# A change to a kernel

A Trainium2 kernel in raw Bass. Each change is traced through the code before it is run; then its result is given, and at the end why.

## The inputs

From the reference program:

~~~python
D_MODEL = 1024
BATCH = 1
SEQ = 512
DEPTH = 2
CHUNK = 64
Q_BLOCK = 128
PLE_DIM = 256
EPS = 1e-6
NEG_INF = -1e30
SGU_WIDTH = 512
SGU_GROUPS = 4
SGU_GROUP_DIM = SGU_WIDTH // SGU_GROUPS
SGU_BLOCK = 128
POOL_WINDOWS = (2, 4, 8, 16)
POOL_WIDTH = 512
POOL_GROUPS = len(POOL_WINDOWS)
POOL_GROUP_DIM = POOL_WIDTH // POOL_GROUPS
MLA_HEADS = 4
MLA_NOPE = 128
MLA_ROPE = 64
MLA_QK = MLA_NOPE + MLA_ROPE
MLA_V = 128
MLA_WIDTH = MLA_HEADS * MLA_V
MLA_Q_RANK = 256
MLA_KV_RANK = 128
ROPE_THETA = 10000.0
SB_HEADS = 4
SB_HEAD_DIM = 128
SB_WIDTH = SB_HEADS * SB_HEAD_DIM
N_BRANCH = 4
IN_SIZES = (SGU_WIDTH, SGU_WIDTH, SGU_WIDTH,
            POOL_WIDTH, POOL_WIDTH,
            MLA_Q_RANK, MLA_KV_RANK, MLA_ROPE, MLA_WIDTH,
            SB_WIDTH, SB_WIDTH, SB_WIDTH, SB_WIDTH,
            N_BRANCH * D_MODEL)
N_IN = sum(IN_SIZES)
kernel_name = 'hybrid_gated_parallel_streaming_block'
~~~

The reference program's inputs, by name, type and shape:

~~~text
x: float32 [1, 512, 1024]
p: float32 [2, 1, 512, 256]
positions: int32 [1, 512]
norm_g: float32 [2, 1024]
w_in: float32 [2, 1024, 9664]
ln_v_g: float32 [2, 512]
ln_v_b: float32 [2, 512]
sgu_w: float32 [2, 4, 128, 128]
sgu_b: float32 [2, 4, 128]
w_a_out: float32 [2, 512, 1024]
pool_w: float32 [2, 4, 128, 128]
pool_scale: float32 [2, 512]
w_b_out: float32 [2, 512, 1024]
cq_norm_g: float32 [2, 256]
w_uq: float32 [2, 256, 768]
ckv_norm_g: float32 [2, 128]
w_ukv: float32 [2, 128, 1024]
q_norm_g: float32 [2, 192]
k_norm_g: float32 [2, 192]
w_c_out: float32 [2, 512, 1024]
w_d_out: float32 [2, 512, 1024]
w_o: float32 [2, 1024, 1024]
w_ple: float32 [2, 256, 1024]
ple_norm_g: float32 [2, 1024]
w_ple_gate: float32 [2, 1024, 1024]
~~~

## The kernel

This version passes the check below. Parts that the changes do not touch are left out, as marked.

~~~python
from contextlib import ExitStack
import numpy as np
import concourse.bass as bass
from concourse import mybir
F32 = mybir.dt.float32
# ... lines 6 to 11 stand in the diff
P = 128
D_MODEL, SEQ, DEPTH = 1024, 512, 2
KD = D_MODEL // P
TB = SEQ // P
G = 4
PLE = 256
ROPE = 64
HALF = ROPE // 2
QK = P + ROPE
EPS = 1e-6
NEG = -1e30
Q_SCALE_C = QK ** -0.5
# ... lines 24 to 27 left out
PAIR = 2
# ... lines 29 to 35 left out
def chunk_order():
    names = [f"lat{i}" for i in range(4)] + [f"av{i}" for i in range(4)] + [f"bx{i}" for i in (3, 2, 1, 0)]
    names += ["bz0", "vp", "bz1", "bz2", "mix", "bz3"]
    for p in range(G // PAIR):
        d = 4 * p
        names += [f"kq{p}", f"gb{d}", f"yb{2 * p}", f"gb{d + 1}", f"gb{d + 2}", f"yb{2 * p + 1}", f"gb{d + 3}",
# ... lines 42 to 74 left out
BZ_BANKS, K_BANK, POOL_BANKS = (7, 4, 6, 5), (6, 4), (1, 0, 6, 5)
# ... lines 76 to 82 left out
def after(n):
    assert n >= 0
    return n + 1
# ... lines 86 to 91 left out
def build(nc, x_in, p_in, pos_in, w_in, par_in, rows_in, const_in, out):
    ctx = ExitStack()
    with ctx:
        def sb(name, shape, dt=F32):
            return ctx.enter_context(nc.sbuf_tensor(name, shape, dt))
# ... lines 97 to 106 left out
        ident = sb("ident", [P, P])
# ... lines 108 to 127 left out
        def plan(start, stop, *items):
            made, o = [], int(start * K)
            for name, shape, dt in items:
                made.append(at(name, o, [P, *shape], dt))
                o += -(-int(np.prod(shape)) * 4 // 32) * 32
            assert o <= stop * K <= ARENA, (items, o)
            return made
# ... lines 135 to 138 left out
        xb, trail_a, trail_b = plan(0, 13, ("xb", [G, WIN], F32), ("trail_a", [WIN], F32), ("trail_b", [WIN], F32))
        n_sq, n_acc, on_diag = plan(24, 32, ("n_sq", [2, SEQ], F32), ("n_acc", [SEQ], F32), ("on_diag", [SEQ], F32))
        n_hi, n_lo = plan(24, 28, ("n_hi", [SEQ], F32R), ("n_lo", [SEQ], F32R))
        cqn_hi, cqn_lo, ckvn_hi, ckvn_lo = plan(
            24, 36, ("cqn_hi", [2, SEQ], F32R), ("cqn_lo", [2, SEQ], F32R), ("ckvn_hi", [SEQ], F32R),
            ("ckvn_lo", [SEQ], F32R))
        vn_hi, vn_lo, rows, mix_off, ln_t = plan(
            36, 58, ("vn_hi", [TB, SEQ], F32R), ("vn_lo", [TB, SEQ], F32R), ("rows", [SEQ], F32),
            ("mix_off", [G, P], F32), ("ln_t", [P], F32))
        lat_t, krs, r_b, n_t, xh = plan(
            58, 79, ("lat_t", [TB, 3 * P], F32), ("krs", [TB, 2, HALF], F32), ("r_b", [SEQ], F32),
            ("n_t", [2, SEQ], F32), ("xh", [TB, SEQ], F32))
        (lat_sq,) = plan(71, 77, ("lat_sq", [TB, 3 * P], F32))
        hi_3, lo_3, hi_2 = plan(65, 71, *[(n, [SEQ], F32R) for n in ("pool_hi3", "pool_lo3", "pool_hi2")])
        lo_2, hi_1 = plan(79, 83, *[(n, [SEQ], F32R) for n in ("pool_lo2", "pool_hi1")])
        lo_1, hi_0, lo_0 = plan(58, 64, *[(n, [SEQ], F32R) for n in ("pool_lo1", "pool_hi0", "pool_lo0")])
        pool_hi, pool_lo = (hi_0, hi_1, hi_2, hi_3), (lo_0, lo_1, lo_2, lo_3)
        (krr,) = plan(83, 84, ("krr", [TB, 2, HALF], F32))
        pos_i, pos_f, freq = plan(22, 23, ("pos_i", [TB], I32), ("pos_f", [TB], F32), ("freq", [G + 1], F32))
        ang, turns, freq_b = plan(22.5, 24, ("ang", [TB, HALF], F32), ("turns", [TB, HALF], F32), ("freq_b", [P], F32))
        (freq_row,) = plan(21.5, 22, ("freq_row", [HALF], F32))
        (c_st,) = plan(16, 20, ("c_st", [CONSTS], F32))
        (merged,) = plan(0, 16, ("merged", [KD, SEQ], F32))
        (mix_t,) = plan(16, 24, ("mix_t", [G, SEQ], F32))
        kn_hi, kn_lo, qn_hi, qn_lo, kr_hi, kr_lo, qr_hi, qr_lo = plan(
            36, 60, *[(n, [PAIR, SEQ], F32R) for n in ("kn_hi", "kn_lo", "qn_hi", "qn_lo")],
# ... lines 165 to 172 stand in the diff
        (q_swap,) = plan(81, 83, ("q_swap", [TB, PAIR, 2, HALF], F32))
        (k_swap,) = plan(13, 14, ("k_swap", [TB, 2, HALF], F32))
        d_hi, d_lo = plan(24, 40, ("d_hi", [WIDE], F32R), ("d_lo", [WIDE], F32R))
        dq_hi, dq_lo, dk_hi, dk_lo, z_s, sp, s_hi, s_lo, sz_a, sz_d = plan(
            40, 72, *[(n, [SEQ], F32R) for n in ("dq_hi", "dq_lo", "dk_hi", "dk_lo")],
            ("z_s", [TRI], F32), ("sp", [TRI], F32), ("s_hi", [TRI], F32R), ("s_lo", [TRI], F32R),
            *[(n, [SEQ], F32) for n in ("sz_a", "sz_d")])
        (past,) = plan(72, 77, ("past", [TRI], F32))
        m_hi, m_lo = plan(40, 72, ("m_hi", [KD, SEQ], F32R), ("m_lo", [KD, SEQ], F32R))
        (m_part,) = plan(72, 76, ("m_part", [2, SEQ], F32))
        (th,) = plan(77, 85, ("th", [4, SEQ], F32))
        (e,) = plan(0, 16, ("e", [KD, SEQ], F32))
        p_raw, p_hi = plan(16, 24, ("p_raw", [2, SEQ], F32), ("p_hi", [2, SEQ], F32R))
        (p_lo,) = plan(32, 36, ("p_lo", [2, SEQ], F32R))
        o_acc, o_sq, o_r, o_t = plan(72, 84, ("o_acc", [SEQ], F32), ("o_sq", [2, SEQ], F32), ("o_r", [SEQ], F32),
                                     ("o_t", [2, SEQ], F32))
        o_hi, o_lo = plan(80, 84, ("o_hi", [SEQ], F32R), ("o_lo", [SEQ], F32R))
        ps = ctx.enter_context(nc.psum_tensor("ps", [P, 8 * 512], F32))
        def bank(b, n=512):
            return ps[:, b * 512:b * 512 + n]
        def banks(b, n, width):
            return ps[:, b * 512:(b + n) * 512].rearrange("p (b c) -> p b c", b=n)[:, :, 0:width]
        def sem(name):
            return ctx.enter_context(nc.semaphore(name))
        def sems(names):
            return [sem(n) for n in names.split()]
        x_loaded = [sem(f"x_loaded{d}") for d in range(KD)]
        pos_loaded, par_loaded, const_loaded, rows_loaded, p_loaded, out_stored = sems(
            "pos_loaded par_loaded const_loaded rows_loaded p_loaded out_stored")
        first_hi_made, first_lo_made, last_half = sems("first_hi_made first_lo_made last_half")
        raw_loaded = [sem(f"raw_loaded{s}") for s in range(RING)]
        slot_done = [sem(f"slot_done{s}") for s in range(RING)]
        w_hi_made, w_lo_made, mix_lo_made, mix_hi_kept = sems("w_hi_made w_lo_made mix_lo_made mix_hi_kept")
        dve_step, act_step = sems("dve_step act_step")
        ones_made, consts_made, rope_args, rope_sines, freq_made, freq_ready, freq_taken = sems(
            "ones_made consts_made rope_args rope_sines freq_made freq_ready freq_taken")
        hx_hi_made, hx_made, n_squared, n_summed, n_split, n_total, n_root = sems(
            "hx_hi_made hx_made n_squared n_summed n_split n_total n_root")
        gain_diag, gain_ready, gain_taken, h_scaled, h_hi_made, h_made = sems(
            "gain_diag gain_ready gain_taken h_scaled h_hi_made h_made")
        lat_squared, lat_var, lat_root, lat_scaled, lat_taken, lat_ready, lat_hi_made, lat_made = sems(
            "lat_squared lat_var lat_root lat_scaled lat_taken lat_ready lat_hi_made lat_made")
        ln_var, ln_root, ln_taken, vn_hi_made, ln_made, wsum_ready, off_made = sems(
            "ln_var ln_root ln_taken vn_hi_made ln_made wsum_ready off_made")
        bx_copied, trail_made, v_ready, v_hi_made, v_made = sems("bx_copied trail_made v_ready v_hi_made v_made")
        pool_hi_made, pool_made, p_ready, pooled, bz_tanh, b_made, b_hi_made, act_b_made = sems(
            "pool_hi_made pool_made p_ready pooled bz_tanh b_made b_hi_made act_b_made")
# ... lines 220 to 226 stand in the diff
        dv_hi_made, dv_made, dq_made, dk_hi_made, dk_made = sems("dv_hi_made dv_made dq_made dk_hi_made dk_made")
        z_ready, z_masked, z_log, past_made, a_exp, at_ready, a_made, a_split, od_ready, od_gated, od_hi_made, act_d_made = sems(
            "z_ready z_masked z_log past_made a_exp at_ready a_made a_split od_ready od_gated od_hi_made act_d_made")
        az_tanh, az_taken, a_gated, a_hi_made, act_a_made, dz_tanh, dz_taken = sems(
            "az_tanh az_taken a_gated a_hi_made act_a_made dz_tanh dz_taken")
        g_tanh, y_ready, y_taken, m_done = sems("g_tanh y_ready y_taken m_done")
        x_moved, ple_hx_made, o_squared, o_summed, o_split, o_total, o_root, o_inv, p_split = sems(
            "x_moved ple_hx_made o_squared o_summed o_split o_total o_root o_inv p_split")
        e_ready, e_taken, gate_scaled, gate_tanh, x_made = sems("e_ready e_taken gate_scaled gate_tanh x_made")
        block = ctx.enter_context(nc.Block())
        def col(l, name, i=0):
            c = l * PARAMS + PC[name].start + i
            return par[:, c:c + 1]
        def sm(name, i=None, n=1):
            s = SM[name]
# ... lines 242 to 247 stand in the diff
            return l * CHUNKS + AT[name]
        def end_of(l, name):
            c = number(l, name)
            return slot_done[c % RING], c // RING + 1
        def done(l, name):
# ... lines 253 to 257 left out
        def gathered(l, name):
# ... lines 259 to 273 left out
            if kind in ("yb", "yc"):
                first = G if kind == "yc" else 0
                return [(to[:, G * u:G * u + G, :], w[S_M1 + 3 * (2 * i + u) + 2, :, first:first + G, :])
# ... lines 277 to 280 left out
            if kind == "kq":
                parts = []
                for h in range(PAIR):
                    s = S_HEAD + 4 * (PAIR * i + h)
                    for k in range(2):
                        o = k * PAIR * QK + h * QK
                        parts.append((flat[:, o:o + P], w[s, :, k, :]))
                        parts.append((flat[:, o + P:o + QK], w[s, :, 2 + k, 0:ROPE]))
                    o = 2 * PAIR * QK + h * P
# ... lines 290 to 294 left out
            return [(by_rows[:, :, s, :], w[c, :, rows_of, :]) for s, c in enumerate(sources)]
# ... lines 296 to 302 left out
                loaded_at[c] = so_far[c % RING]
        @block.sync
        def _(sync):
            def load(l, name):
                c = number(l, name)
                if c >= RING:
# ... lines 309 to 314 stand in the diff
            sync.wait_ge(par_loaded, 16)
            load_x(1)
            load(0, "lat1")
            sync.wait_ge(hx_hi_made, after(0))
            load_x(2)
            load_x(3)
# ... lines 321 to 330 left out
            for l in range(DEPTH):
                for name in ORDER:
                    if name == ROWS_BY:
                        if l:
                            sync.wait_ge(*end_of(l - 1, "wo7"))
                        sync.dma_start(ln_t[0:2 * G, :], rows_in[l, 0:2].rearrange("u (g p) -> (u g) p", p=P)).then_inc(
                            rows_loaded, 16)
                        sync.dma_start(rows[:], rows_in[l, 2].partition_broadcast(P)).then_inc(rows_loaded, 16)
# ... lines 339 to 344 stand in the diff
                sync.wait_ge(x_made, after((DEPTH - 1) * KD + d))
                sync.dma_start(out[:, d * SEQ:(d + 1) * SEQ], tile(x, d)).then_inc(out_stored, 16)
            half = SEQ // 2
            for u in range(2):
                o = (KD - 1) * SEQ + u * half
                sync.wait_ge(x_made, after(DEPTH * KD - 1 + u))
                sync.dma_start(out[:, o:o + half], x[:, o:o + half]).then_inc(out_stored, 16)
            sync.wait_ge(out_stored, 16 * (KD + 1))
        @block.gpsimd
        def _(pool):
# ... lines 355 to 383 left out
        def _(pe):
# ... lines 385 to 398 left out
            def project_rows(l, name, i, hi, lo, b, n=SEQ, rope_frequencies=False, taken=None):
# ... lines 400 to 402 left out
                for u in range(2):
                    k = 2 * i + u
                    if rope_frequencies and u:
                        pe.wait_ge(freq_made, after(0))
                        pe.wait_ge(lat_taken, after(0))
                        pe.transpose(ps[:, FREQ_AT:FREQ_AT + P], freq_b[:], ident[:]).then_inc(freq_ready, 1)
# ... lines 409 to 534 left out
            def branch_b(l, d, b, before, n):
# ... lines 536 to 544 left out
                last.then_inc(done(l, f"yb{d // 2}") if d % 2 else yb_ready, 1)
# ... lines 546 to 571 left out
            def attend(n, head, b):
                pe.wait_ge(pt_made, after(n))
                at_ = (G + head) * SEQ
                for kb in range(TB):
                    c = slice(COL_AT[kb], COL_AT[kb] + SEQ - kb * P)
                    v = slice(at_ + kb * P, at_ + (kb + 1) * P)
                    last = mm3(ps[:, b * 512 + kb * P:(b + 1) * 512], act_hi[:, v], act_lo[:, v], pt_hi[:, c], pt_lo[:, c],
                               kb == 0, kb == TB - 1)
                last.then_inc(oc_ready, 1)
            def pair_c(l, p):
                d, head, n, lp = 4 * p, PAIR * p, l * G + PAIR * p, l * 2 + p
# ... lines 583 to 585 left out
                k_at = slice(2 * PAIR * QK, 2 * PAIR * QK + PAIR * P)
                kb, fill = K_BANK[p], 10 - K_BANK[p]
                if p == 0:
                    pe.wait_ge(act_b_made, after(l * G + 2))
                for t in range(TB):
                    o = ps[:, kb * 512 + t * PAIR * P:kb * 512 + (t + 1) * PAIR * P]
# ... lines 592 to 594 left out
                for t in range(TB):
# ... lines 596 to 602 left out
                    for k in range(2):
                        c = slice(k * PAIR * QK, (k + 1) * PAIR * QK)
                        last = mm3(bank(t, PAIR * QK), cqn_hi[:, k, t * P:(t + 1) * P], cqn_lo[:, k, t * P:(t + 1) * P],
                                   q_hi[:, c], q_lo[:, c], k == 0, k == 1)
                last.then_inc(done(l, f"kq{p}"), 1)
                if p == 0:
                    gate_b(l, d, fill, mix_taken, l * G + 3)
                    branch_b(l, d, fill + 1, act_b_made, l * G + 3)
                else:
                    gate_b(l, d, fill, cz_taken, n - 2)
# ... lines 613 to 634 stand in the diff
                scores(n)
                gate_b(l, d + 3, 6, gb_tanh, l * KD + d + 2)
                to_keys(n, 0)
                branch_b(l, d + 3, 7, yb_taken, l * KD + d + 2)
                attend(n, head, 0)
                pe.wait_ge(gb_tanh, after(l * KD + d + 3))
# ... lines 641 to 643 left out
                pe.wait_ge(yb_taken, after(l * KD + d + 3))
                attend(n + 1, head + 1, 7)
            def stick_scores(n):
                pe.wait_ge(dq_made, after(n))
                pe.wait_ge(dk_made, after(n))
                for b in (3, 2, 0, 1):
                    s, keys = ROW_AT[b], (b + 1) * P
                    last = mm3(ps[:, s:s + keys], tile(dq_hi, b, P), tile(dq_lo, b, P), dk_hi[:, 0:keys],
# ... lines 652 to 654 left out
            def stick_keys(n):
                pe.wait_ge(a_exp, after(n * 3 + 2))
                for kb in (0, 1, 3, 2):
                    for qb in range(kb, TB):
                        o = COL_AT[kb] + (qb - kb) * P
                        i = ROW_AT[qb] + kb * P
                        last = pe.transpose(ps[:, o:o + P], sp[:, i:i + P], ident[:])
                last.then_inc(at_ready, 1)
            def stick_attend(n, head):
# ... lines 664 to 666 left out
                for kb in range(TB):
                    c = slice(COL_AT[kb], COL_AT[kb] + SEQ - kb * P)
                    v = slice(head * SEQ + kb * P, head * SEQ + (kb + 1) * P)
                    last = mm3(ps[:, 3 * 512 + kb * P:4 * 512], d_hi[:, v], d_lo[:, v], s_hi[:, c], s_lo[:, c],
# ... lines 671 to 803 left out
        def _(act):
            made = [0]
            def weights_up_to(l, name, ahead=0):
                stop = min(number(l, name) + ahead + 1, DEPTH * CHUNKS)
                for c in range(made[0], stop):
                    s, n = c % RING, width(ORDER[c % CHUNKS])
                    act.wait_ge(raw_loaded[s], loaded_at[c])
                    act.activation(w_hi_t[s][:, 0:n, :], w_raw_t[s][:, 0:n, :], ACT.Copy).then_inc(w_hi_made, 1)
                made[0] = max(made[0], stop)
            def gained(l, d):
                act.activation(tile(act_hi, d), tile(x, d), ACT.Copy, scale=col(l, "norm", d)).then_inc(hx_hi_made, 1)
# ... lines 815 to 821 left out
            for d in range(KD):
# ... lines 823 to 825 left out
                else:
                    act.activation(tile(act_hi, 0), tile(x, 0), ACT.Copy, scale=col(0, "norm", 0)).then_inc(hx_hi_made, 1)
                    act.wait_ge(raw_loaded[0], loaded_at[0])
                    act.activation(w_hi_t[0][:, 4:8, :], w_raw_t[0][:, 4:8, :], ACT.Copy).then_inc(w_hi_made, 1)
# ... lines 830 to 833 left out
            def front(l):
# ... lines 835 to 842 left out
                act.activation(r_b[:], bank(7), ACT.Sqrt, bias=eps[:], scale=1.0 / D_MODEL).then_inc(n_root, 1)
# ... lines 844 to 856 left out
                for k in range(KD):
                    act.wait_ge(h_scaled, after(l * KD + k))
                    act.activation(tile(h_hi, k), n_t[:, k % 2, :], ACT.Copy).then_inc(h_hi_made, 1)
# ... lines 860 to 864 left out
                def copied(g):
                    act.wait_ge(*end_of(l, f"bx{g}"))
                    act.activation(xb[:, g, PAD:WIN], bank(g), ACT.Copy).then_inc(bx_copied, 1)
                def norm_high(t):
                    act.wait_ge(ln_taken, after(l * TB + t))
                    act.activation(vn_hi[:, t, :], xh[:, t, :], ACT.Copy).then_inc(vn_hi_made, 1)
                def pool_high(g):
                    act.wait_ge(trail_made, after(l * G + 3 - g))
                    act.activation(pool_hi[g][:], xb[:, g, PAD:WIN], ACT.Copy).then_inc(pool_hi_made, 1)
                def latents_high(u, o, gain):
                    act.wait_ge(lat_ready, after(l * 3 + u))
                    act.activation(o, bank(4 + u), ACT.Copy, scale=gain).then_inc(lat_hi_made, 1)
# ... lines 877 to 896 left out
                def bz(g, b):
                    act.wait_ge(*end_of(l, f"bz{g}"))
                    act.activation(tile(sz_b, g), bank(b), ACT.Tanh, scale=0.5).then_inc(bz_tanh, 1)
# ... lines 900 to 902 left out
                for t in range(TB):
                    act.wait_ge(v_ready, after(l * TB + t))
                    act.activation(by_head(act_hi[:, WIDE:2 * WIDE], t), bank(t).rearrange("p (h c) -> p h c", h=G),
                                   ACT.Copy).then_inc(v_hi_made, 1)
                bz(1, 4)
                weights_up_to(l, "mix")
                for g in reversed(range(G)):
# ... lines 910 to 913 left out
                    act.activation(tile(pooled_t, g), bank(POOL_BANKS[g]), ACT.Copy, scale=sm("pool_gain", g)).then_inc(
                        pooled, 1)
                def b_high(g):
                    act.wait_ge(b_made, after(l * G + g))
                    act.activation(tile(act_hi, g), bank(BZ_BANKS[g]), ACT.Copy).then_inc(b_hi_made, 1)
# ... lines 919 to 932 left out
            def gate_b(l, d, b):
                act.wait_ge(*end_of(l, f"gb{d}"))
                if l or d > 1:
                    act.wait_ge(yb_taken, after(l * KD + d - 2))
                act.activation(th_b[:, d % 2, :], bank(b), ACT.Tanh, scale=0.5).then_inc(gb_tanh, 1)
            def exponentials(n, h):
                sc = 3 * h * 512
                for k, blocks in enumerate(GROUPS):
                    act.wait_ge(s_max, after(n * 3 + k))
                    for b in blocks:
                        s = slice(ROW_AT[b], ROW_AT[b] + (b + 1) * P)
                        last = act.activation(prob[:, s], ps[:, sc + s.start:sc + s.stop], ACT.Exp,
                                              bias=sm("bias", h * TB + b), scale=sm("rq", b * PAIR + h),
                                              accum_out=sm("total", h * TB + b))
                    last.then_inc(exp_made, 1)
            def keys_high(n, h):
                act.wait_ge(pt_ready, after(n))
                sc = 3 * h * 512
                for a, b in PIECES:
                    act.activation(pt_hi[:, a:b], ps[:, sc + a:sc + b], ACT.Copy).then_inc(pt_hi_made, 1)
            def gate_c(l, head, b):
                act.wait_ge(*end_of(l, f"cz{head}"))
                if l or head:
                    act.wait_ge(act_c_made, after(l * G + head - 1))
                act.activation(sz_c[:], bank(b), ACT.Tanh, scale=0.5).then_inc(cz_tanh, 1)
            def out_high(n, head, b):
                act.wait_ge(oc_gated, after(n))
                act.activation(tile(act_hi, G + head), bank(b), ACT.Copy).then_inc(oc_hi_made, 1)
# ... lines 961 to 966 stand in the diff
                                   ACT.Square).then_inc(k_squared, 1)
                act.wait_ge(*end_of(l, kq))
                for t in range(TB):
                    act.activation(q_sq[:, t].rearrange("p h c -> p (h c)"), bank(t, PAIR * QK),
# ... lines 971 to 990 stand in the diff
                exponentials(n, 0)
                weights_up_to(l, kq, 8)
                gate_b(l, d + 3, 6)
                keys_high(n, 0)
                exponentials(n + 1, 1)
# ... lines 996 to 1002 left out
            def key_d(l, head):
                act.wait_ge(*end_of(l, f"dk{head}"))
                act.activation(dk_hi[:], bank(5), ACT.Copy).then_inc(dk_hi_made, 1)
                weights_up_to(l, f"dk{head}", 3)
            def gate(l, name, i, b):
# ... lines 1008 to 1010 left out
                act.activation(th[:, i % 4, :], bank(b), ACT.Tanh, scale=0.5).then_inc(g_tanh, 1)
                weights_up_to(l, name, 3)
            def heads_d(l):
                for i in range(4):
                    act.wait_ge(*end_of(l, f"dv{i}"))
                    if i == 3:
                        for t in range(TB):
                            act.activation(by_head(d_hi[:], t), bank(t).rearrange("p (h c) -> p h c", h=G),
                                           ACT.Copy).then_inc(dv_hi_made, 1)
# ... lines 1020 to 1025 left out
                for head in range(G):
                    n = l * G + head
                    magnitudes, exps = [], []
                    for k, (a, b) in enumerate(PIECES):
                        act.wait_ge(z_masked, after(n * 3 + k))
                        act.activation(z_s[:, a:b], ps[:, a:b], ACT.Abs).then_inc(act_step, 1)
                        magnitudes.append(own.next())
                    for (a, b), k in zip(PIECES, magnitudes):
                        act.wait_ge(act_step, k)
                        act.activation(z_s[:, a:b], z_s[:, a:b], ACT.Exp, scale=-1.0).then_inc(act_step, 1)
# ... lines 1036 to 1042 left out
                    act.activation(sz_a[:], bank(7), ACT.Tanh, scale=0.5).then_inc(az_tanh, 1)
# ... lines 1044 to 1053 left out
                    act.activation(tile(act_hi, head), bank(6), ACT.Copy).then_inc(a_hi_made, 1)
# ... lines 1055 to 1059 left out
                    for a, b in PIECES:
                        act.activation(s_hi[:, a:b], ps[:, a:b], ACT.Copy).then_inc(a_made, 1)
# ... lines 1062 to 1064 left out
                    act.activation(sz_d[:], bank(7), ACT.Tanh, scale=0.5).then_inc(dz_tanh, 1)
# ... lines 1066 to 1070 left out
                    act.activation(tile(d_hi, head), bank(3), ACT.Copy).then_inc(od_hi_made, 1)
# ... lines 1072 to 1088 left out
            def tail(l):
# ... lines 1090 to 1096 left out
                for d in range(KD):
# ... lines 1098 to 1101 left out
                    act.activation(e[:, d, :], bank(4 + d % 4), ACT.Copy).then_inc(e_taken, 1)
# ... lines 1103 to 1105 left out
                act.activation(o_r[:], bank(0), ACT.Sqrt, bias=eps[:], scale=1.0 / D_MODEL).then_inc(o_root, 1)
# ... lines 1107 to 1109 left out
                for d in range(KD + 1):
                    if 0 < d < KD - 1 and l + 1 < DEPTH:
                        next_layer(d - 1)
                    if l + 1 == DEPTH and d == KD - 1:
                        for u in range(2):
                            t = o_t[:, d % 2, u * SEQ // 2:(u + 1) * SEQ // 2]
                            act.wait_ge(gate_scaled, after(n0 + d + u))
                            act.activation(t, t, ACT.Tanh, scale=0.5).then_inc(gate_tanh, 1)
                    elif d < KD:
                        act.wait_ge(gate_scaled, after(n0 + d))
                        act.activation(o_t[:, d % 2, :], o_t[:, d % 2, :], ACT.Tanh, scale=0.5).then_inc(gate_tanh, 1)
# ... lines 1121 to 1132 left out
        def _(dve):
# ... lines 1134 to 1137 left out
            def low(o, src, hi_part):
                return dve.tensor_tensor(o, src, hi_part.bitcast(F32), ALU.subtract)
            def gained_low(o, src, gain, hi_part):
                return dve.scalar_tensor_tensor(o, src, gain, hi_part.bitcast(F32), ALU.mult, ALU.subtract)
            def gained(l, d):
                n = l * KD + d
                dve.wait_ge(hx_hi_made, after(n))
                gained_low(tile(act_lo, d), tile(x, d), col(l, "norm", d), tile(act_hi, d)).then_inc(hx_made, 1)
# ... lines 1146 to 1151 left out
            def over(t, shape, axis):
                return t.unsqueeze(axis).broadcast_to(shape)
            def constants_taken():
                dve.wait_ge(const_loaded, 16)
                dve.tensor_copy(ident[:], c_st[:, CC["ident"]])
# ... lines 1157 to 1181 left out
            for d in range(KD):
                if d == 1:
                    dve.wait_ge(w_hi_made, after(0))
                    low(w_lo_t[0][:, 4:8, :], w_raw_t[0][:, 4:8, :], w_hi_t[0][:, 4:8, :]).then_inc(first_lo_made, 1)
                if d and d % 2 == 0:
                    i = d // 2
                    dve.wait_ge(w_hi_made, after(i))
                    low(w_lo_t[i][:], w_raw_t[i][:], w_hi_t[i][:]).then_inc(first_lo_made, 1)
                gained(0, d)
            def gain_rows(l):
                dve.tensor_scalar(gain_d[:, 0:ROPE], ident[:, 0:ROPE], col(l, "qr"), None, ALU.mult)
                dve.tensor_scalar(gain_d[:, ROPE:P], ident[:, 0:ROPE], col(l, "kr"), None, ALU.mult).then_inc(
# ... lines 1194 to 1196 left out
            def front(l):
                dve.wait_ge(n_summed, after(l * KD + KD - 1))
                settle(dve.tensor_copy(n_hi[:], n_acc[:]))
                low(n_lo[:], n_acc[:], n_hi[:]).then_inc(n_split, 1)
# ... lines 1201 to 1224 left out
                dve.tensor_tensor(krs[:].rearrange("p t a c -> p t (a c)"), lat[:, :, 3 * P:LAT],
                                  over(sm("r"), [P, TB, ROPE], 2), ALU.mult).then_inc(lat_taken, 1)
# ... lines 1227 to 1231 left out
                if l == 0:
                    dve.wait_ge(freq_ready, after(0))
                    dve.tensor_copy(freq_row[:], ps[:, FREQ_AT:FREQ_AT + HALF]).then_inc(freq_taken, 1)
# ... lines 1235 to 1237 left out
                for k in range(KD + 1):
# ... lines 1239 to 1243 left out
                    if k:
                        dve.wait_ge(h_hi_made, after(l * KD + k - 1))
                        low(tile(h_lo, k - 1), n_t[:, (k - 1) % 2, :], tile(h_hi, k - 1)).then_inc(h_made, 1)
# ... lines 1247 to 1276 left out
                def pool_split(g):
                    dve.wait_ge(pool_hi_made, after(l * G + 3 - g))
                    low(pool_lo[g][:], xb[:, g, PAD:WIN], pool_hi[g][:]).then_inc(pool_made, 1)
                def norm_low(t):
                    dve.wait_ge(vn_hi_made, after(l * TB + t))
                    low(vn_lo[:, t, :], xh[:, t, :], vn_hi[:, t, :]).then_inc(ln_made, 1)
                def latents_low(u, o, h, gain):
                    dve.wait_ge(lat_hi_made, after(l * 3 + u))
                    gained_low(o, bank(4 + u), gain, h).then_inc(lat_made, 1)
# ... lines 1286 to 1322 left out
                def b_low(g):
                    dve.wait_ge(b_hi_made, after(l * G + g))
                    low(tile(act_lo, g), bank(BZ_BANKS[g]), tile(act_hi, g)).then_inc(act_b_made, 1)
# ... lines 1326 to 1351 left out
                for g in range(G):
# ... lines 1353 to 1356 left out
                    dve.scalar_tensor_tensor(mix_t[:, g, :].rearrange("p (t s) -> p t s", t=TB),
                                             bank(g).rearrange("p (t s) -> p t s", t=TB), sm("ln_col", g),
                                             over(mix_off[:, g, :], [P, TB, P], 1), ALU.mult, ALU.add).then_inc(
# ... lines 1360 to 1363 left out
            def branch_b(l, d, b):
                dve.wait_ge(gb_tanh, after(l * KD + d))
                if d % 2:
                    dve.wait_ge(*end_of(l, f"yb{d // 2}"))
# ... lines 1368 to 1393 left out
            def keys_low(n, h):
                sc = 3 * h * 512
                for k, (a, b) in enumerate(PIECES):
                    dve.wait_ge(pt_hi_made, after(n * 3 + k))
                    last = low(pt_lo[:, a:b], ps[:, sc + a:sc + b], pt_hi[:, a:b])
# ... lines 1399 to 1403 left out
            def branch_c(n, head, b):
# ... lines 1405 to 1407 left out
                low(tile(act_lo, G + head), bank(b), tile(act_hi, G + head)).then_inc(act_c_made, 1)
            def pair_c(l, p):
                d, head, n, lp = 4 * p, PAIR * p, l * G + PAIR * p, l * 2 + p
                kb, fill = K_BANK[p], 10 - K_BANK[p]
                dve.wait_ge(k_squared, after(lp * 2 + 1))
                settle(dve.tensor_reduce(sm("qk_sum", 8, 8), k_sq[:].rearrange("p t h c -> p (t h) c"), AXIS_X, ALU.add))
                pairs = [P, TB, PAIR]
                dve.tensor_tensor(sm("qk_sum", 8, 8).rearrange("p (t h) -> p t h", h=PAIR),
                                  sm("qk_sum", 8, 8).rearrange("p (t h) -> p t h", h=PAIR),
                                  over(sm("kr_sum"), pairs, 2), ALU.add)
                for u in range(2):
                    dve.wait_ge(q_squared, after(lp * TB + 2 * u + 1))
# ... lines 1420 to 1422 left out
                dve.wait_ge(q_taken, after(lp))
                wide, half = [P, TB, PAIR, ROPE], [P, TB, PAIR, HALF]
                q = banks(0, TB, PAIR * QK).rearrange("p t (h c) -> p t h c", h=PAIR)[:, :, :, P:QK]
                cos = q_cos[:].rearrange("p t a c -> p t (a c)")
                dve.tensor_tensor(q_rot[:].rearrange("p t h a c -> p t h (a c)"), q, over(cos, wide, 2), ALU.mult)
                dve.tensor_tensor(q_swap[:, :, :, 1, :], q[:, :, :, 0:HALF], over(q_sin[:, :, 0, :], half, 2), ALU.mult)
                settle(dve.tensor_tensor(q_swap[:, :, :, 0, :], q[:, :, :, HALF:ROPE], over(q_sin[:, :, 1, :], half, 2),
                                         ALU.mult))
                dve.tensor_tensor(q_rot[:], q_rot[:], q_swap[:], ALU.add).then_inc(q_rotated, 1)
                dve.wait_ge(qk_root, after(lp))
                settle(dve.reciprocal(sm("qk_inv"), sm("qk_root")))
# ... lines 1434 to 1454 stand in the diff
                keys_low(n, 0)
                maxima(n + 1, 1)
                branch_b(l, d + 3, 7)
                probabilities(n + 1, 1)
                gate_c(n, 6)
# ... lines 1460 to 1464 left out
            def query_d(l, head):
                dve.wait_ge(*end_of(l, f"dq{head}"))
                settle(dve.tensor_scalar(dq_hi[:], bank(4), Q_SCALE_D, None, ALU.mult))
                gained_low(dq_lo[:], bank(4), Q_SCALE_D, dq_hi[:]).then_inc(dq_made, 1)
            def key_d(n):
                dve.wait_ge(dk_hi_made, after(n))
                low(dk_lo[:], bank(5), dk_hi[:]).then_inc(dk_made, 1)
            def heads_d(l):
                for t in range(TB):
                    dve.wait_ge(dv_hi_made, after(l * TB + t))
                    low(by_head(d_lo[:], t), bank(t).rearrange("p (h c) -> p h c", h=G), by_head(d_hi[:], t)).then_inc(
# ... lines 1476 to 1478 left out
                for head in range(G):
                    n = l * G + head
                    for k, blocks in enumerate(GROUPS):
                        dve.wait_ge(z_ready, after(n * 3 + k))
                        for b in blocks:
                            own = ps[:, ROW_AT[b] + b * P:ROW_AT[b] + (b + 1) * P]
# ... lines 1485 to 1487 left out
                    for k, (a, b) in enumerate(PIECES):
# ... lines 1489 to 1495 left out
                        dve.tensor_tensor(sp[:, a:b], ps[:, a:b], past[:, a:b], ALU.subtract).then_inc(past_made, 1)
# ... lines 1497 to 1504 left out
                    low(tile(act_lo, head), bank(6), tile(act_hi, head)).then_inc(act_a_made, 1)
# ... lines 1506 to 1517 left out
                    low(tile(d_lo, head), bank(3), tile(d_hi, head)).then_inc(act_d_made, 1)
            def merge(l):
# ... lines 1520 to 1525 left out
                for i in range(KD // 2):
# ... lines 1527 to 1535 left out
                    for u in range(2):
# ... lines 1537 to 1544 left out
                        gained_low(m_lo[:, d, :], merged[:, d, :], 0.5, m_hi[:, d, :]).then_inc(m_done, 1)
            def tail(l):
                n0 = l * KD
                for d in range(KD):
# ... lines 1549 to 1552 left out
                    gained_low(tile(h_lo, d), tile(x, d), col(l, "ple", d), tile(h_hi, d)).then_inc(ple_hx_made, 1)
# ... lines 1554 to 1559 left out
                    if d == 1:
                        dve.wait_ge(p_loaded, (l + 1) * 16)
                        settle(dve.tensor_copy(p_hi[:], p_raw[:]))
                        low(p_lo[:], p_raw[:], p_hi[:]).then_inc(p_split, 1)
                dve.wait_ge(o_summed, after(n0 + KD - 1))
                settle(dve.tensor_copy(o_hi[:], o_acc[:]))
                low(o_lo[:], o_acc[:], o_hi[:]).then_inc(o_split, 1)
# ... lines 1567 to 1620 left out
def weight_chunks(w, l):
# ... lines 1622 to 1630 left out
    def head_weights(g):
        qn, qr = blocks(w_uq[:, g, :P]), blocks(w_uq[:, g, P:])
# ... lines 1633 to 1651 left out
def constants():
    row, col = np.arange(P)[:, None], np.arange(P)[None, :]
    t = np.arange(PAD)
    win = np.array([2 << g for g in range(G)])
    half = ROPE // 2
    freq = (np.float32(10000.0) ** (-np.arange(half, dtype=np.float32) / np.float32(half))).astype(np.float32)
    parts = dict(
        ident=(row == col), ones=np.ones((P, P)), negtri=-1.0 * (row >= col), neg_i=NEG * (row == col),
# ... lines 1660 to 1693 left out
~~~

## The check

Each version is built for the chip and then run in the instruction-level simulator with its race detector on. The run must end, and the outputs must be finite and agree with the reference within bounds. A version can fail by a data race, a semaphore race, a deadlock, NaN or inf, wrong values, a read of memory that it has not written, or a refusal by the build. The simulator fills memory that was never written with NaN and refuses most reads of bytes that still belong to an earlier tile. The race detector takes semaphore waits and drains, with what follows from them, as order. Queue order serves between TensorE's matmuls and transposes, except in the row-tile case below; on another engine it does not order a compute instruction's write after an earlier compute instruction's read, whatever the distance. It also counts as data races, when nothing orders them, two engines on one PSUM bank and 32-partition quadrant, reads included; two matmuls from different row tiles of one tiling mode into one bank and quadrant; and two Pool instructions in which different Q7 cores both read or both write the same 16 partitions, the cores being counted from each operand's start partition. A wait on an engine's compute instruction covers its earlier compute instructions. Most reads of SBUF or PSUM bytes last written under another tensor's name are refused, padding included.

## Change 1, to the kernel above

~~~diff
--- before.py
+++ after.py
@@ -6,6 +6,7 @@
 F32R = mybir.dt.float32r
 BF16 = mybir.dt.bfloat16
 I32 = mybir.dt.int32
+U16 = mybir.dt.uint16
 ALU = mybir.AluOpType
 ACT = mybir.ActivationFunctionType
 AXIS_X = mybir.AxisListType.X
@@ -165,8 +166,11 @@
             *[(n, [SEQ], F32R) for n in ("kr_hi", "kr_lo", "qr_hi", "qr_lo")])
         k_sq, q_sq = plan(36, 46, ("k_sq", [TB, PAIR, P], F32), ("q_sq", [TB, PAIR, QK], F32))
         k_tok, q_tok, k_rot, q_rot = plan(
-            60, 72, ("k_tok", [TB, PAIR, P], F32), ("q_tok", [TB, PAIR, P], F32),
+            60, 72, ("k_tok", [PAIR, TB, P], F32), ("q_tok", [PAIR, TB, P], F32),
             ("k_rot", [TB, PAIR, 2, HALF], F32), ("q_rot", [TB, PAIR, 2, HALF], F32))
+        k_half, k_turned, q_half, q_turned, kr_half, kr_turned, qr_half, qr_turned = plan(
+            36, 60, *[(n, [PAIR, SEQ], F32) for n in ("k_half", "k_turned", "q_half", "q_turned")],
+            *[(n, [SEQ], F32) for n in ("kr_half", "kr_turned", "qr_half", "qr_turned")])
         prob, pt_hi, pt_lo, sz_c, th_b, tmp = plan(
             60, 83, ("prob", [TRI], F32), ("pt_hi", [TRI], F32R), ("pt_lo", [TRI], F32R), ("sz_c", [SEQ], F32),
             ("th_b", [2, SEQ], F32), ("tmp", [SEQ], F32))
@@ -220,7 +224,8 @@
         mix_ready, mix_taken, krr_made = sems("mix_ready mix_taken krr_made")
         k_ready, k_squared, q_squared, q_taken, qk_var, qk_root, k_made, q_rotated = sems(
             "k_ready k_squared q_squared q_taken qk_var qk_root k_made q_rotated")
-        t_ready, t_hi_made, t_made = sems("t_ready t_hi_made t_made")
+        t_split, t_merged, t_hi_made, t_made = sems("t_split t_merged t_hi_made t_made")
+        t_turned = [sem(f"t_turned{b}") for b in range(3)]
         s_ready, s_max, exp_made, p_made, pt_ready, pt_hi_made, pt_made, oc_ready, oc_gated, oc_hi_made, act_c_made = sems(
             "s_ready s_max exp_made p_made pt_ready pt_hi_made pt_made oc_ready oc_gated oc_hi_made act_c_made")
         gb_tanh, yb_ready, yb_taken, cz_tanh, cz_taken = sems("gb_tanh yb_ready yb_taken cz_tanh cz_taken")
@@ -242,6 +247,17 @@
             return small[:, s] if i is None else small[:, s.start + i:s.start + i + n]
         def by_head(t, block):
             return t.rearrange("p (h t c) -> p h t c", h=G, t=TB)[:, :, block, :]
+        def halves(t):
+            return t.bitcast(U16).rearrange("p (s u) -> p u s", u=2)
+        def planes(t):
+            return t.bitcast(U16).rearrange("p (u s) -> p u s", u=2)
+        TURNED = ((q_tok[:, 0], q_half[:, 0, :], q_turned[:, 0, :]), (q_tok[:, 1], q_half[:, 1, :], q_turned[:, 1, :]),
+                  (q_rot[:], qr_half[:], qr_turned[:]),
+                  (k_tok[:, 0], k_half[:, 0, :], k_turned[:, 0, :]), (k_tok[:, 1], k_half[:, 1, :], k_turned[:, 1, :]),
+                  (k_rot[:], kr_half[:], kr_turned[:]))
+        def flat_tok(b):
+            t = TURNED[b][0]
+            return t.rearrange("p t h a c -> p (t h a c)") if b in (2, 5) else t.rearrange("p t c -> p (t c)")
         def tile(t, i, n=SEQ):
             return t[:, i * n:(i + 1) * n]
         def number(l, name):
@@ -309,6 +325,14 @@
                     sync.wait_ge(slot_done[c % RING], c // RING)
                 for to, part in gathered(l, name):
                     sync.dma_start(to, part).then_inc(raw_loaded[c % RING], 16)
+            def turn(lp, first):
+                for b in range(first, first + 3):
+                    sync.wait_ge(t_split, after(lp * 6 + b))
+                    if b > 2:
+                        sync.wait_ge(t_merged, after(lp * 6 + b - 3))
+                    _, half, turned = TURNED[b]
+                    sync.dma_start_transpose(turned.bitcast(U16).rearrange("p (j s) -> p j s", j=2 * TB),
+                                             half.bitcast(U16)).then_inc(t_turned[b % 3], 16)
             def load_x(d):
                 sync.dma_start(tile(x, d), x_in[:, d * SEQ:(d + 1) * SEQ]).then_inc(x_loaded[d], 16)
             load_x(0)
@@ -339,6 +363,8 @@
                     if name == "wo0":
                         sync.wait_ge(act_a_made, after(l * G + G - 1))
                         sync.dma_start(p_raw[:], p_in[l]).then_inc(p_loaded, 16)
+                    if name in ("yb1", "gb3", "yb3", "gb7"):
+                        turn(l * 2 + (name in ("yb3", "gb7")), 0 if name.startswith("yb") else 3)
                     if l or not (name.startswith("lat") or name == "av0"):
                         load(l, name)
             for d in range(KD - 1):
@@ -613,22 +639,6 @@
                     branch_b(l, d, fill + 1, act_c_made, n - 1)
                 gate_b(l, d + 1, fill, gb_tanh, l * KD + d)
                 branch_b(l, d + 1, fill + 1, yb_taken, l * KD + d)
-                pe.wait_ge(k_made, after(lp))
-                pe.wait_ge(q_taken, after(lp))
-                pe.wait_ge(q_rotated, after(lp))
-                for b, t_of in enumerate((lambda t: k_tok[:, t, 0, :], lambda t: k_tok[:, t, 1, :],
-                                          lambda t: k_rot[:, t], lambda t: q_tok[:, t, 0, :], lambda t: q_rot[:, t],
-                                          lambda t: q_tok[:, t, 1, :])):
-                    if p == 0 and b == 4:
-                        pe.wait_ge(gb_tanh, after(l * KD + d + 1))
-                    if p == 0 and b == 5:
-                        pe.wait_ge(yb_taken, after(l * KD + d + 1))
-                    for t in range(TB):
-                        i = t_of(t)
-                        if b in (2, 4):
-                            i = i.rearrange("p h a c -> p (h a c)")
-                        last = pe.transpose(ps[:, b * 512 + t * P:b * 512 + (t + 1) * P], i, ident[:])
-                    last.then_inc(t_ready, 1)
                 gate_b(l, d + 2, 6, gb_tanh, l * KD + d + 1)
                 branch_b(l, d + 2, 7, yb_taken, l * KD + d + 1)
                 pe.wait_ge(t_made, after(lp * 6 + 5))
@@ -961,6 +971,8 @@
             def pair_c(l, p):
                 d, head, n, lp = 4 * p, PAIR * p, l * G + PAIR * p, l * 2 + p
                 kq, kb, fill = f"kq{p}", K_BANK[p], 10 - K_BANK[p]
+                def split(b):
+                    act.activation(planes(TURNED[b][1]), halves(flat_tok(b)), ACT.Copy).then_inc(t_split, 1)
                 act.wait_ge(k_ready, after(lp))
                 for b in range(2):
                     act.activation(k_sq[:, 2 * b:2 * b + 2].rearrange("p t h c -> p (t h c)"), bank(kb + b),
@@ -971,20 +983,28 @@
                                    ACT.Square).then_inc(q_squared, 1)
                 act.wait_ge(krr_made, after(l))
                 for t in range(TB):
-                    last = act.activation(q_tok[:, t], bank(t, PAIR * QK).rearrange("p (h c) -> p h c", h=PAIR)[:, :, 0:P],
+                    last = act.activation(q_tok[:, :, t, :], bank(t, PAIR * QK).rearrange("p (h c) -> p h c", h=PAIR)[:, :, 0:P],
                                           ACT.Copy)
                 last.then_inc(q_taken, 1)
                 weights_up_to(l, kq, 3)
                 act.wait_ge(qk_var, after(lp))
                 act.activation(sm("qk_root"), sm("qk_sum"), ACT.Sqrt, bias=eps[:], scale=1.0 / QK).then_inc(qk_root, 1)
+                act.wait_ge(q_taken, after(lp))
+                split(0)
+                split(1)
+                act.wait_ge(q_rotated, after(lp))
+                split(2)
                 gate_b(l, d, fill)
                 weights_up_to(l, kq, 4)
+                act.wait_ge(k_made, after(lp))
+                for b in (3, 4, 5):
+                    split(b)
                 gate_b(l, d + 1, fill)
                 weights_up_to(l, kq, 5)
-                for b, (o, gain) in enumerate(((kn_hi[:, 0], "kn"), (kn_hi[:, 1], "kn"), (kr_hi[:], None),
-                                               (qn_hi[:, 0], "qn"), (qr_hi[:], None), (qn_hi[:, 1], "qn"))):
-                    act.wait_ge(t_ready, after(lp * 6 + b))
-                    act.activation(o, bank(b), ACT.Copy, scale=col(l, gain) if gain else 1.0).then_inc(t_hi_made, 1)
+                for b, (o, gain) in enumerate(((qn_hi[:, 0], "qn"), (qn_hi[:, 1], "qn"), (qr_hi[:], None),
+                                               (kn_hi[:, 0], "kn"), (kn_hi[:, 1], "kn"), (kr_hi[:], None))):
+                    act.wait_ge(t_merged, after(lp * 6 + b))
+                    act.activation(o, flat_tok(b), ACT.Copy, scale=col(l, gain) if gain else 1.0).then_inc(t_hi_made, 1)
                 weights_up_to(l, kq, 6)
                 gate_b(l, d + 2, 6)
                 weights_up_to(l, kq, 7)
@@ -1434,21 +1454,31 @@
                 dve.tensor_scalar(sm("rq"), sm("qk_inv", 0, 8), Q_SCALE_C, None, ALU.mult)
                 dve.tensor_scalar(sm("neg_rq"), sm("qk_inv", 0, 8), -Q_SCALE_C, None, ALU.mult)
                 for b in range(2):
-                    dve.tensor_tensor(k_tok[:, 2 * b:2 * b + 2].rearrange("p t h c -> p (t h) c"),
-                                      bank(kb + b).rearrange("p (u c) -> p u c", u=4),
-                                      over(sm("qk_inv", 8 + 4 * b, 4), [P, 4, P], 2), ALU.mult)
+                    dve.tensor_tensor(k_tok[:, :, 2 * b:2 * b + 2, :].rearrange("p h t c -> p t h c"),
+                                      bank(kb + b).rearrange("p (t h c) -> p t h c", t=2, h=PAIR),
+                                      over(sm("qk_inv", 8 + 4 * b, 4).rearrange("p (t h) -> p t h", h=PAIR),
+                                           [P, 2, PAIR, P], 3), ALU.mult)
                 k_inv = sm("qk_inv", 8, 8).rearrange("p (t h) -> p t h", h=PAIR)
                 dve.tensor_tensor(k_rot[:].rearrange("p t h a c -> p t h (a c)"),
                                   over(krr[:].rearrange("p t a c -> p t (a c)"), wide, 2), over(k_inv, wide, 3),
                                   ALU.mult).then_inc(k_made, 1)
+                def merge_halves(b):
+                    dve.wait_ge(t_turned[b % 3], 16 * after(lp * 2 + b // 3))
+                    dve.tensor_copy(halves(flat_tok(b)), planes(TURNED[b][2])).then_inc(t_merged, 1)
+                def turned_low(b):
+                    o, h, gain = ((qn_lo[:, 0], qn_hi[:, 0], "qn"), (qn_lo[:, 1], qn_hi[:, 1], "qn"),
+                                  (qr_lo[:], qr_hi[:], None), (kn_lo[:, 0], kn_hi[:, 0], "kn"),
+                                  (kn_lo[:, 1], kn_hi[:, 1], "kn"), (kr_lo[:], kr_hi[:], None))[b]
+                    dve.wait_ge(t_hi_made, after(lp * 6 + b))
+                    (gained_low(o, flat_tok(b), col(l, gain), h) if gain else low(o, flat_tok(b), h)).then_inc(t_made, 1)
                 branch_b(l, d, fill + 1)
+                for b in range(6):
+                    merge_halves(b)
+                    if b > 2:
+                        turned_low(b - 3)
                 branch_b(l, d + 1, fill + 1)
-                for b, (o, h, gain) in enumerate((
-                        (kn_lo[:, 0], kn_hi[:, 0], "kn"), (kn_lo[:, 1], kn_hi[:, 1], "kn"), (kr_lo[:], kr_hi[:], None),
-                        (qn_lo[:, 0], qn_hi[:, 0], "qn"), (qr_lo[:], qr_hi[:], None),
-                        (qn_lo[:, 1], qn_hi[:, 1], "qn"))):
-                    dve.wait_ge(t_hi_made, after(lp * 6 + b))
-                    (gained_low(o, bank(b), col(l, gain), h) if gain else low(o, bank(b), h)).then_inc(t_made, 1)
+                for b in range(3, 6):
+                    turned_low(b)
                 branch_b(l, d + 2, 7)
                 maxima(n, 0)
                 probabilities(n, 0)
~~~

### Trace

1. Hunks in order.
- `U16` is added.
- `k_tok`, `q_tok` become `[PAIR, TB, P]`. Eight F32 tensors `*_half`, `*_turned` are added at 36-60 KiB.
- Semaphore `t_ready` gives way to `t_split`, `t_merged`, and three `t_turned`.
- Helpers `halves`, `planes`, `TURNED`, `flat_tok` are added.
- Sync gains `turn(lp, first)`: three DMA transposes per call, at names `yb1`, `gb3`, `yb3`, `gb7`.
- PE loses its transposes into banks 0-5, with waits on `k_made`, `q_taken`, `q_rotated`, `gb_tanh`, `yb_taken`.
- ACT gains `split(b)`. The high parts now read `flat_tok(b)` instead of `bank(b)`.
- DVE writes `k_tok` in the new layout, and gains `merge_halves` and `turned_low`.

2. Space. Four `[2, 512]` F32 tensors take 4 KiB each (16 KiB) and four `[512]` take 2 KiB each (8 KiB). 36 + 24 = 60, exactly the stop. `k_half` 36-40, `k_turned` 40-44, `q_half` 44-48, `q_turned` 48-52, `kr_half` 52-54, `kr_turned` 54-56, `qr_half` 56-58, `qr_turned` 58-60. Those are the bytes of `kn_hi`, `kn_lo`, `qn_hi`, `qn_lo`, `kr_hi`, `kr_lo`, `qr_hi`, `qr_lo`. No arena growth.

3. Is the permutation right? `planes(half)` holds u16 at u*512 + t*128 + c on token partition s. The source is 128 x 1024, and the destination view is `(j s)` with j = 8. If block j = 4u + t is transposed, turned[c, j, s] = half[s, j*128 + c]. `planes(turned)` then gives position u*512 + t*128 + s, and `halves(flat_tok)` puts it at word t*128 + s, half u. Word (c, t*128 + s) is tok[s, t, c], what the removed PE transposes gave. For b = 2 and 5 the inner 128 is `(h a c)`, also as before. The result is a right layout, given that block reading of the DMA.

4. Are the values exact through u16? ACT and DVE compute in fp32, and integers to 65535 are exact there. Both views are `[P, 2, 512]`. All of it is SBUF, so the narrow PSUM write rule does not apply.

5. Is the DMA legal? "DMA: Bandwidth & Descriptors" of the Trainium skill asks for HWDGE, an SBUF destination, 2-byte data, partitions in multiples of 16 and 32-byte alignment. Sync issues it, and 128 partitions and starts at multiples of 2 KiB in the arena fit. The page names bf16 and fp16 as the 2-byte types, so uint16 is a small open point. All printed transposing DMAs are on one stream, so the corruption between two streams does not arise from them.

6. New `k_tok` operands. The output is `[P, t2, h2, c128]` with strides 128, 512, 1. The input bank is viewed `(t h c)`, and the scalar `sm("qk_inv", 8+4b, 4)` as `(t h)` broadcast over c. Old index t*2 + h is kept. Three free dims are also what the instructions that write `q_swap` use, with unmergeable strides in their input `q`. ACT's `q_tok[:, :, t, :]` is `[P, 2, 128]`, matching its input.

7. First writes over old bytes. `split(0)` writes 44-46 while `q_sq` holds 40-46. DVE reads `q_sq` before `qk_var`, and ACT has `act.wait_ge(qk_var, after(lp))` before it. `split(3)` writes `k_half` at 36-38 over `k_sq`; DVE read that before `qk_var` too. For lp 1 the bytes were PE score operands of lp 0; ACT has waited on `end_of(l, kq)`, a later PE instruction. For lp 0 `vn_hi` and `vn_lo` were PE operands of `mix`, earlier than `kq0`. The readers of `rows` and `ln_t` are partly left out; printed `mix_off` reads on DVE precede `q_rotated`. Closed on the printed lines.

8. Does ACT read what is written? `split(0)` follows `act.wait_ge(q_taken, after(lp))`, which covers all four copies. `split(2)` follows `q_rotated`. `split(3..5)` follow `k_made`, placed on `k_rot`, the last DVE write of the three. DMA reads wait on `t_split`: lp 0 b 0 needs 1, b 5 needs 6; lp 3 b 5 needs 24.

9. `t_turned[b % 3]`: b 0 waits 16*(2lp + 1), b 3 waits 16*(2lp + 2); at lp 3, 112 and 128. Can two DMAs share the count in flight? DMA b 3 is issued after `t_merged` >= 6lp + 1, and that merge waited for the 16 of b 0. The next lp's b 0 needs a `t_split` that ACT reaches only after waiting on all six `t_merged`. So no wait can be met by mixed increments.

10. Overwrites after the turn. `merge_halves(0)` writes `q_tok` words, whose last reader is `split(0)`; the chain `t_split`, DMA, `t_turned` orders it. ACT writes `qn_hi[:, 0]` over `q_half[:, 0]` after `t_merged`, hence after the DMA read. DVE writes `qn_lo[:, 0]` over `q_turned[:, 0]`, which DVE itself read in the merge. Queue order is not enough for that write, but `t_hi_made` was incremented by ACT after its wait on `t_merged`, so `dve.wait_ge(t_hi_made, ...)` orders it. The same wait covers the reread of merged `flat_tok`. Each `_hi` sits on its own `_half` and each `_lo` on its own `_turned`, for b 3, 4, 5 also.

11. PSUM after PE lost its waits. For p = 0, K lies in banks 6 and 7, and `gate_b(l, d + 2, 6, gb_tanh, l*KD + d + 1)` writes bank 6. Is DVE's read of it ordered? `gb_tanh` for d + 1 comes from ACT after `act.wait_ge(k_made, after(lp))`, so yes. Bank 7 waits on `yb_taken` d + 1, a DVE increment later than `k_made`. For p = 1, banks 6 and 7 last held gate and branch d + 1, the very ones awaited. Score banks 0-5 are entered after `t_made` lp*6 + 5; that increment follows DVE's `q_rotated`, K reads and `branch_b(l, d + 1)`, and through `t_hi_made` ACT's `q_taken` and gate reads. Closed.

12. Deadlock: sync stops before loading `yb1` (kq + 5). ACT reaches `split(0..2)` after `weights_up_to(l, kq, 3)`, i.e. `gb1`, already issued. Sync then loads `yb1` and stops before `gb3` (kq + 6). ACT's `split(3..5)` need `gate_b(l, d)` and ahead 4, `gb2`, also issued. `t_merged` 0-2 need DVE past `branch_b(l, d)`, which needs gb0 and yb0 only. Ahead 5 is `yb1`, loaded after the first turn. Ahead 6, `gb3`, comes after all high copies.

13. DVE and ACT crossing: DVE runs merge 0, 1, 2, 3, low 0, merge 4, low 1, merge 5, low 2, then `branch_b(l, d + 1)`. ACT passes `gate_b(l, d + 1)` with PE needing only `gb_tanh` d, then copies 0 to 5. Low 0 needs copy 0, which needs merge 0; copy 4 needs merge 4, which needs low 0. No cycle. PE's `branch_b(l, d + 1)` needs `yb_taken` d, incremented before the merges. The ring depth and ACT's prefetch between pairs (lines 996-1002) are left out; the printed lookahead is near three chunks, short of `yb3`.

14. Weighing. Ordering, layout and counts all close on printed lines. The riskiest new access is the DMA transpose with DVE's later write over `*_turned`, closed by `dve.wait_ge(t_hi_made, after(lp * 6 + b))`. What remains is builder acceptance of the uint16, 3-D-destination transpose, and the left-out prefetch. A pass is forecast.

Verdict before the run: it passes the check (chance of passing: 75 in 100).

### Result

The version passed the check. It also gave the right result on a Trainium2 chip.

## Why change 1 passed

A near version failed with a semaphore race:

~~~text
SemaphoreRace: DVE (I-10441) waits for semaphore $191 t_turned >= 16, which can be met by SP (I-258) (incremented it to 16) and also by SP (I-262) (incremented it to 48): on hardware the wait may pass after either.
~~~

From that version to this one:

~~~diff
--- before.py
+++ after.py
@@ -225,5 +225,6 @@
         k_ready, k_squared, q_squared, q_taken, qk_var, qk_root, k_made, q_rotated = sems(
             "k_ready k_squared q_squared q_taken qk_var qk_root k_made q_rotated")
-        t_split, t_turned, t_merged, t_hi_made, t_made = sems("t_split t_turned t_merged t_hi_made t_made")
+        t_split, t_merged, t_hi_made, t_made = sems("t_split t_merged t_hi_made t_made")
+        t_turned = [sem(f"t_turned{b}") for b in range(3)]
         s_ready, s_max, exp_made, p_made, pt_ready, pt_hi_made, pt_made, oc_ready, oc_gated, oc_hi_made, act_c_made = sems(
             "s_ready s_max exp_made p_made pt_ready pt_hi_made pt_made oc_ready oc_gated oc_hi_made act_c_made")
@@ -328,7 +329,9 @@
                 for b in range(first, first + 3):
                     sync.wait_ge(t_split, after(lp * 6 + b))
+                    if b > 2:
+                        sync.wait_ge(t_merged, after(lp * 6 + b - 3))
                     _, half, turned = TURNED[b]
                     sync.dma_start_transpose(turned.bitcast(U16).rearrange("p (j s) -> p j s", j=2 * TB),
-                                             half.bitcast(U16)).then_inc(t_turned, 16)
+                                             half.bitcast(U16)).then_inc(t_turned[b % 3], 16)
             def load_x(d):
                 sync.dma_start(tile(x, d), x_in[:, d * SEQ:(d + 1) * SEQ]).then_inc(x_loaded[d], 16)
@@ -1461,5 +1464,5 @@
                                   ALU.mult).then_inc(k_made, 1)
                 def merge_halves(b):
-                    dve.wait_ge(t_turned, 16 * after(lp * 6 + b))
+                    dve.wait_ge(t_turned[b % 3], 16 * after(lp * 2 + b // 3))
                     dve.tensor_copy(halves(flat_tok(b)), planes(TURNED[b][2])).then_inc(t_merged, 1)
                 def turned_low(b):
~~~

The weak point is the completion count of the three transposing DMAs that one `turn` call issues back to back. In the near version all of them raised one `t_turned` by 16, and DVE waited with `16 * after(lp * 6 + b)`. The message shows the wait for 16 can be met by SP (I-258), which brings the count to 16, and by SP (I-262), which brings it to 48; likely these are the first and third transposes of the first call. The Trainium skill's DMA page gives the chip's reason: the engines of a DMA finish independently, so two DMAs in flight on one semaphore can fill the count before the first has landed.

Here `.then_inc(t_turned[b % 3], 16)` gives each transpose of a call its own semaphore. Reuse by b = 3, 4, 5 is held back by `sync.wait_ge(t_merged, after(lp * 6 + b - 3))`: DVE raises `t_merged` only after its wait on the earlier transpose of that semaphore. At lp 0, b 0 is awaited at 16 and b 3 at 32. Across pairs, `t_split` for the next b = 0 comes from ACT after its waits on all six `t_merged` values, so 48 cannot be approached early. The rule comes from the message and the skill page; the ordering comes from the code.

The trace in hindsight. The forecast was right. Step 9 decided it: it asked whether two DMAs could share a count in flight and closed that with the `t_merged` wait and the `t_split` chain. Recounted, lp 3 gives 16 * 7 = 112 and 16 * 8 = 128, as stated.

Step 11's "that increment follows DVE's `q_rotated`, K reads and `branch_b(l, d + 1)`" is borne out by the printed DVE order.

Steps 7 and 13 rested partly on left-out lines: the readers of `rows` and `ln_t`, and the prefetch between pairs. The pass settles both for the simulator. The chip run with the right result settles step 5's doubt over uint16 and step 3's block reading of the transpose.

To carry over. When several DMAs are issued before the first is awaited, check that each one awaited separately has its own semaphore while in flight, and that the next DMA's increment of that semaphore is ordered after the wait on the previous one or after the increments which that wait counts.
